# A change to a kernel

A Trainium2 kernel in Tile. Each change is traced through the code before it is run; then its result is given, and at the end why.

## The inputs

From the reference program:

~~~python
D_MODEL = 1024
BATCH = 1
SEQ = 512
DEPTH = 2
POOL_WIDTH = D_MODEL // 4
FOURIER_WIDTH = D_MODEL // 4
ATTN_WIDTH = D_MODEL // 2
POOL_WINDOWS = (2, 4, 8, 16)
N_POOL_GROUPS = len(POOL_WINDOWS)
POOL_GROUP_DIM = POOL_WIDTH // N_POOL_GROUPS
N_FOURIER_GROUPS = 4
FOURIER_GROUP_DIM = FOURIER_WIDTH // N_FOURIER_GROUPS
ATTN_HEADS = 4
ATTN_HEAD_DIM = ATTN_WIDTH // (2 * ATTN_HEADS)
ATTN_V_DIM = 2 * ATTN_HEAD_DIM
Q_BLOCK = 128
D_FF = 2816
IN_COLS = POOL_WIDTH + FOURIER_WIDTH + 3 * ATTN_WIDTH
NORM_EPS = 1e-6
kernel_name = "hybrid_pool_fourier_diffattn_macaron_encoder"
_drawn_inputs = setup_inputs
def setup_inputs(seed: int = 0) -> dict:
    key = jax.random.key(seed)
    ks = jax.random.split(key, 24)
    f32 = jnp.float32
    def nrm(k, shape, fan_in):
        return jax.random.normal(k, shape, f32) * (fan_in ** -0.5)
    def gain(k, shape):
        return 1.0 + 0.05 * jax.random.normal(k, shape, f32)
    return {
        "x": jax.random.normal(ks[0], (BATCH, SEQ, D_MODEL), f32),
        "ffn1_norm": gain(ks[1], (DEPTH, D_MODEL)),
        "ffn1_w_gate": nrm(ks[2], (DEPTH, D_MODEL, D_FF), D_MODEL),
        "ffn1_w_up": nrm(ks[3], (DEPTH, D_MODEL, D_FF), D_MODEL),
        "ffn1_w_down": nrm(ks[4], (DEPTH, D_FF, D_MODEL), D_FF),
        "mix_norm": gain(ks[5], (DEPTH, D_MODEL)),
        "w_in": nrm(ks[6], (DEPTH, D_MODEL, IN_COLS), D_MODEL),
        "pool_w": nrm(ks[7], (DEPTH, N_POOL_GROUPS, POOL_GROUP_DIM, POOL_GROUP_DIM), POOL_GROUP_DIM),
        "pool_scale": gain(ks[8], (DEPTH, POOL_WIDTH)),
        "fourier_w": nrm(ks[9], (DEPTH, FOURIER_WIDTH, FOURIER_WIDTH), FOURIER_WIDTH),
        "lam_q1": 0.1 * jax.random.normal(ks[10], (DEPTH, ATTN_HEAD_DIM), f32),
        "lam_k1": 0.1 * jax.random.normal(ks[11], (DEPTH, ATTN_HEAD_DIM), f32),
        "lam_q2": 0.1 * jax.random.normal(ks[12], (DEPTH, ATTN_HEAD_DIM), f32),
        "lam_k2": 0.1 * jax.random.normal(ks[13], (DEPTH, ATTN_HEAD_DIM), f32),
        "attn_head_norm": gain(ks[14], (DEPTH, ATTN_WIDTH)),
        "w_out": nrm(ks[15], (DEPTH, D_MODEL, D_MODEL), D_MODEL),
        "ffn2_norm": gain(ks[16], (DEPTH, D_MODEL)),
        "ffn2_w_gate": nrm(ks[17], (DEPTH, D_MODEL, D_FF), D_MODEL),
        "ffn2_w_up": nrm(ks[18], (DEPTH, D_MODEL, D_FF), D_MODEL),
        "ffn2_w_down": nrm(ks[19], (DEPTH, D_FF, D_MODEL), D_FF),
        "final_norm": gain(ks[20], (D_MODEL,)),
    }
def setup_inputs(seed=0):
    import zlib
    import numpy as np
    out = dict(_drawn_inputs(seed))
    spreads = {}
    factors = {'lam_k1': 2.683}
    for name, (base, spread) in spreads.items():
        noise = np.random.default_rng([zlib.crc32(name.encode()), seed]).standard_normal(out[name].shape)
        drawn = base * np.exp(spread * noise) if base else spread * noise
        out[name] = __import__('jax').numpy.asarray(drawn.astype(out[name].dtype))
    for name, factor in factors.items():
        out[name] = (out[name] * factor).astype(out[name].dtype)
    return out
~~~

## The kernel

This version passes the check below.

~~~python
import math
import numpy as np
import concourse.bass as bass
from concourse import mybir
from concourse.masks import make_identity
F32 = mybir.dt.float32
F32R = mybir.dt.float32r
I32 = mybir.dt.int32
AF = mybir.ActivationFunctionType
ALU = mybir.AluOpType
PSUM = bass.MemoryType.PSUM
ADD, SUB, MUL, MAX = ALU.add, ALU.subtract, ALU.mult, ALU.max
P = 128
D = 1024
S = 512
L = 2
DFF = 2816
NF = DFF // P
KT = D // P
NK = KT // 2
NPAIR = NF // 2
CHUNKS = ((0, 4), (4, 8), (8, 11))
TH = S // 2
AHEAD = 3
RAWS = 5
NH = 4
EPS = 1e-6
POOL_WINDOWS = (2, 4, 8, 16)
SLOPES = [2.0 ** (-8.0 * (h + 1) / NH) for h in range(NH)]
NT = S // 2 + 2
NG = 54
NWARM = 8
ORDER = (
    "P0 N L P1 E1 P2 E0 S01 S11 S13 E2 V0 S03 S00 S10 S12 S22 S02 S21 T0 V1 GD VE TD T1 X0 S23 S20 Y0 P3 "
    "T2 PD X1 E3 Y1 A GH S30 S32 AE0 AE1 F PL0 X2 S31 S33 PL1 FE0 T3 W0a FE1 Y2 FG0 W1a FG1 TB X3 FD1 FD0 "
    "Y3 W0b W1b W2 W3"
).split()
C_FFN1, C_MIX, C_FFN2, C_FIN = 0, 16, 32, 48
C_PS, C_HN, C_IC, NSMALL = 56, 60, 68, 100
ON_VECTOR = set("AE0 AE1 FE0 FE1 M0 M1 M2 M3 P1 P2 R3 S01 S02 S21 S31 S33 V1 W3 X0 X3 Y2 Y3".split())
ON_SCALAR = set("S01 S03 S10 S11 S12 S20 S30 S32 S33".split())
def build(tc, xt, gu, dn, qk, wv, wfa, wo, pw, fw, small, lamv, alibi, dft_c, dft_s, out):
    nc = tc.nc
    V, A, G, T = nc.vector, nc.scalar, nc.gpsimd, nc.tensor
    with (
        tc.tile_pool(name="const", bufs=1) as cp,
        tc.tile_pool(name="stage", bufs=7) as stp,
        tc.tile_pool(name="whi", bufs=4) as whp,
        tc.tile_pool(name="wlo", bufs=4) as wlp,
        tc.tile_pool(name="act", bufs=4) as atp,
        tc.tile_pool(name="gen", bufs=NG) as gp,
        tc.tile_pool(name="col", bufs=1) as colp,
        tc.tile_pool(name="psum", bufs=8, space=PSUM) as pp,
    ):
        cnt = [0]
        def g(dt=F32, w=S, name="g"):
            cnt[0] += 1
            return gp.tile([P, w], dt, tag="g", name=f"{name}_{cnt[0]}")
        def col(w, name, bufs):
            cnt[0] += 1
            return colp.tile([P, w], F32, tag=name, bufs=bufs, name=f"{name}_{cnt[0]}")
        def bank(name):
            cnt[0] += 1
            return pp.tile([P, S], F32, tag="b", name=f"{name}_{cnt[0]}")
        def wide(name):
            cnt[0] += 1
            return atp.tile([P, 1024], F32, tag="t", name=f"{name}_{cnt[0]}")
        def f(t):
            return t.bitcast(F32)
        def split(src, hi, lo, lo_eng=None):
            A.activation(hi, src, AF.Copy)
            (lo_eng or V).tensor_tensor(lo, src, f(hi), SUB)
        def mm3(o, lh, ll, rh, rl, start, stop):
            T.matmul(o, lh, rh, start=start, stop=False)
            T.matmul(o, lh, rl, start=False, stop=False)
            T.matmul(o, ll, rh, start=False, stop=stop)
        raws, recipes = [], []
        def raw(src, w=1024, plus=None):
            raws.append((src, w, plus))
            return len(raws) - 1
        def operand_of(t, w=1024, eng=V, then=None):
            recipes.append((t, w, eng, then))
        for l in range(L):
            for n in range(2):
                i = 2 * l + n
                if n:
                    src = {f"P{h}": qk[l, h] for h in range(NH)}
                    src |= {"V0": wv[l, 0], "V1": wv[l, 1], "A": wfa[l, 1], "F": wfa[l, 0]}
                    src |= {"W0a": wo[l, 0], "W1a": wo[l, 1], "W2": wo[l, 2], "W3": wo[l, 3]}
                    for x in ORDER:
                        if x in src:
                            for z in range(2):
                                operand_of(raw(src[x][:, z * 1024 : (z + 1) * 1024]), eng=V if x in ON_VECTOR else None)
                for c0, c1 in CHUNKS:
                    tail = []
                    for u in range(c0, c1):
                        a11, a21, a22, a12 = [gu[i, u][:, q * 1024 : (q + 1) * 1024] for q in range(4)]
                        if not raws:
                            for x in (a11, a12, a21, a22):
                                operand_of(raw(x))
                            continue
                        t, t11 = raw(a21, plus=a22), raw(a11)
                        t12, t22 = raw(a12), raw(a22)
                        if u == 1 and i == 0:
                            for x, then in ((t11, a21), (t, a11), (t11, None), (t, a12), (t12, None)):
                                operand_of(x, then=then)
                            tail = [(t22, None), (t, None)]
                            continue
                        for x, then in [(t, a11), (t11, a21)] + tail + [(t, a12), (t11, None), (t12, None)]:
                            operand_of(x, then=then)
                        tail = [(t22, None), (t, None)]
                    for x, then in tail:
                        operand_of(x, then=then)
                    for m in range(KT):
                        w = 2 * (c1 - c0) * P
                        operand_of(raw(dn[i, m][:, 2 * c0 * P : 2 * c1 * P], w), w)
        tiles, ready = {}, {}
        pos = [0, 0, 0]
        def load(upto, parts=1):
            while pos[1] < min(len(raws), upto):
                src, w, plus = raws[pos[1]]
                st = stp.tile([P, 1024], F32, tag="st", name=f"st{pos[1]}")
                q = w // parts
                for j in range(parts):
                    nc.sync.dma_start(st[:, j * q : (j + 1) * q], src[:, j * q : (j + 1) * q])
                if plus is not None:
                    G.dma_start(st[:, 0:w], plus, accum_op=ADD)
                tiles[pos[1]] = st
                pos[1] += 1
        def produce(i, parts=1, between=None):
            src, w, eng, then = recipes[i]
            load(src + RAWS)
            t = tiles[src]
            hi = whp.tile([P, 1024], F32R, tag="hi", name=f"hi{i}")
            lo = wlp.tile([P, 1024], F32R, tag="lo", name=f"lo{i}")
            q = w // parts
            for j in range(parts):
                s = slice(j * q, (j + 1) * q)
                if eng is not None:
                    split(t[:, s], hi[:, s], lo[:, s], eng)
                    if between:
                        between(j)
                    continue
                A.activation(hi[:, s], t[:, s], AF.Copy)
                A.activation(lo[:, s], f(hi[:, s]), AF.Copy, scale=-1.0)
                G.dma_start(lo[:, s], t[:, s], accum_op=ADD)
            if then is not None:
                G.dma_start(t[:, 0:w], then, accum_op=ADD)
            ready[i] = hi, lo
        def upto(n):
            while pos[2] < min(len(recipes), n):
                produce(pos[2])
                pos[2] += 1
        def operand(ahead=True):
            i = pos[0]
            pos[0] += 1
            if ahead:
                upto(i + AHEAD + 1)
            return ready.pop(i)
        def weights():
            return (*operand(), *operand())
        sm = cp.tile([P, NSMALL], F32, name="sm")
        nc.sync.dma_start(sm, small)
        X = [cp.tile([P, S], F32, name=f"x{k}") for k in range(KT)]
        load(1, NK)
        for c in range(2):
            for k in range(0, KT, 2):
                (nc.sync if c else nc.scalar).dma_start(X[k][:, c * TH : (c + 1) * TH], xt[k][:, c * TH : (c + 1) * TH])
        load(2)
        for k in range(1, KT, 2):
            nc.sync.dma_start(X[k], xt[k])
        load(RAWS)
        al = cp.tile([P, 896], F32, name="al")
        ident = cp.tile([P, P], F32, name="ident")
        make_identity(nc, ident)
        ones = cp.tile([P, P], F32R, name="ones")
        onef = cp.tile([P, P], F32, name="onef")
        V.memset(onef, 1.0)
        V.tensor_copy(ones, onef)
        warm = g(w=1, name="warm")
        A.activation(warm, onef[:, 0:1], AF.Silu)
        idle0, idle = g(), g(F32R)
        V.memset(idle0, 0.0)
        V.tensor_copy(idle, idle0)
        wb = bank("idle")
        for n in range(NWARM):
            T.matmul(wb, ones, idle, start=n == 0, stop=n == NWARM - 1)
        zf = [cp.tile([P, P], F32, name=f"zf{i}") for i in range(2)]
        for z in zf:
            G.memset(z, 0.0)
        C5 = 1.5 ** 0.2
        D0 = C5 ** (1.0 / 3.0)
        GUESS = 519526879.0 + round(math.log2(D0) * 2.0 ** 23)
        def rsqrt(ss, n, act):
            v = g(name="v")
            if act:
                A.activation(v, ss, AF.Copy, bias=-0.5 * EPS, scale=-0.5 / n)
            else:
                V.tensor_scalar(v, ss, -0.5 / n, -0.5 * EPS, MUL, ADD)
            return rsqrt_of(v, act)
        def rsqrt_of(v, act, w=S):
            y, t = (g(name="y"), g(name="t")) if w == S else (col(w, "ny", 3), col(w, "nt", 2))
            def square():
                if act:
                    A.activation(t, y, AF.Square)
                else:
                    V.tensor_tensor(t, y, y, MUL)
            V.tensor_scalar(y.bitcast(I32), v.bitcast(I32), -0.5, GUESS, MUL, ADD)
            square()
            V.tensor_tensor(t, t, v, MUL)
            V.scalar_tensor_tensor(y, t, 1.5 * D0 * D0, y, ADD, MUL)
            square()
            V.tensor_tensor(t, t, v, MUL)
            V.scalar_tensor_tensor(t, t, 2.5 / C5**3, t, ADD, MUL)
            V.scalar_tensor_tensor(y, t, 1.875 / C5, y, ADD, MUL)
            return y
        def total(hi, lo):
            b = bank("ss")
            T.matmul(b, ones, hi, start=True, stop=False)
            T.matmul(b, ones, lo, start=False, stop=True)
            return b
        one = cp.tile([P, 1], F32, name="one")
        V.memset(one, 1.0)
        def columns(sq):
            b = bank("ss")
            for i in range(4):
                T.matmul(b[:, i : i + 1], sq[:, i * P : (i + 1) * P], one, start=True, stop=True)
            return b[:, 0:4]
        def spread(y):
            r, dg = bank("r"), g(name="dg")
            for i in range(4):
                V.tensor_scalar(dg[:, i * P : (i + 1) * P], ident, y[:, i : i + 1], None, MUL)
            T.matmul(r, onef, dg, start=True, stop=True)
            return r
        class Norm:
            def __init__(self, c):
                self.c, self.h, self.l, self.acc, self.col, self.r = c, {}, {}, None, None, None
            def feed(self, k):
                self.scaled(k)
                self.squared(k)
            def scaled(self, k):
                gain = sm[:, self.c + k : self.c + k + 1]
                self.h[k], self.l[k] = g(F32R, name="xh"), g(F32R, name="xl")
                V.tensor_scalar(self.h[k], X[k], gain, None, MUL)
                V.scalar_tensor_tensor(self.l[k], X[k], gain, f(self.h[k]), MUL, SUB)
            def square(self, k):
                sq = g(name="sq")
                A.activation(sq, X[k], AF.Square)
                return sq
            def add(self, sq):
                if self.acc is None:
                    self.acc = sq
                else:
                    V.tensor_tensor(self.acc, self.acc, sq, ADD)
            def squared(self, k):
                self.add(self.square(k))
            def factor(self):
                v = col(4, "nv", 2)
                V.tensor_scalar(v, columns(self.acc), -0.5 / D, -0.5 * EPS, MUL, ADD)
                self.col = rsqrt_of(v, False, 4)
            def spread(self):
                self.r = g(name="r")
                A.activation(self.r, spread(self.col), AF.Copy)
            def end(self):
                if self.r is None:
                    if self.col is None:
                        self.factor()
                    self.spread()
        class PairNorm(Norm):
            def __init__(self, c):
                super().__init__(c)
                self.b, self.x = {}, {}
            def scaled(self, k):
                gain = sm[:, self.c + k : self.c + k + 1]
                self.b[k] = g(name="xg")
                A.activation(self.b[k], X[k], AF.Copy, scale=gain)
                if k % 2 == 0:
                    return
                b1, b2 = self.b.pop(k - 1), self.b.pop(k)
                self.x[k // 2] = self.joined(b1, b2)
            def joined(self, b1, b2, res=None):
                c0, c1 = slice(0, TH), slice(TH, S)
                ta, tb = g(name="ta"), g(name="tb")
                V.tensor_tensor(ta[:, c0], b1[:, c0], b1[:, c1], SUB)
                V.tensor_tensor(ta[:, c1], b1[:, c1], b2[:, c1], SUB)
                V.tensor_tensor(tb[:, c0], ta[:, c1], b1[:, c0], SUB)
                V.tensor_tensor(tb[:, c1], b2[:, c0], tb[:, c0], ADD)
                src = [(ta, (5, 7)), (tb, (6, 4))]
                if res is None:
                    one = g(F32R, name="xo")
                    split(b1[:, c0], one[:, c0], one[:, c1])
                    res = {1: (one[:, c0], one[:, c1])}
                    src.append((b2, (2, 3)))
                for src, js in src:
                    hi, lo = g(F32R, name="xh"), g(F32R, name="xl")
                    split(src, hi, lo)
                    for j, c in zip(js, (c0, c1)):
                        res[j] = hi[:, c], lo[:, c]
                return res
            def plain(self, k, c):
                gain = sm[:, self.c + k : self.c + k + 1]
                s, c0, c1 = slice(c * TH, (c + 1) * TH), slice(0, TH), slice(TH, S)
                o = g(F32R, name="xo")
                A.activation(o[:, c0], X[k][:, s], AF.Copy, scale=gain)
                V.scalar_tensor_tensor(o[:, c1], X[k][:, s], gain, f(o[:, c0]), MUL, SUB)
                self.x.setdefault(k // 2, {})[1 - c] = o[:, c0], o[:, c1]
            def second(self, k):
                gain = sm[:, self.c + k : self.c + k + 1]
                hi, lo = g(F32R, name="xh"), g(F32R, name="xl")
                A.activation(hi, X[k], AF.Copy, scale=gain)
                V.scalar_tensor_tensor(lo, X[k], gain, f(hi), MUL, SUB)
                for c in range(2):
                    s = slice(c * TH, (c + 1) * TH)
                    self.x[k // 2][2 + c] = hi[:, s], lo[:, s]
            def sums(self, p):
                b = [g(name="xg") for _ in range(2)]
                for z in range(2):
                    k = 2 * p + z
                    A.activation(b[z], X[k], AF.Copy, scale=sm[:, self.c + k : self.c + k + 1])
                self.joined(*b, self.x[p])
        class Final:
            def __init__(self):
                self.acc, self.xg = None, {}
            def feed(self, k):
                sq = g(name="sq")
                A.activation(sq, X[k], AF.Square)
                gain = sm[:, C_FIN + k : C_FIN + k + 1]
                self.xg[k] = g(name="xg")
                A.activation(self.xg[k], X[k], AF.Copy, scale=gain)
                if self.acc is None:
                    self.acc = sq
                elif k < KT - 1:
                    G.tensor_tensor(self.acc, self.acc, sq, ADD)
                else:
                    self.last = sq
            def finish(self):
                v = col(4, "nv", 2)
                V.tensor_scalar(v, columns(self.acc), -0.5 / D, -0.5 * EPS, MUL, ADD)
                V.scalar_tensor_tensor(v, columns(self.last), -0.5 / D, v, MUL, ADD)
                r = spread(rsqrt_of(v, False, 4))
                for k in range(KT):
                    t = g(name="out")
                    V.tensor_tensor(t, r, self.xg[k], MUL)
                    (nc.sync if k % 2 else nc.scalar).dma_start(out[k], t)
        def pair(b, w, rh, rl, ks=range(KT), steps=((0, 4), (4, 7), (7, 8)), between=None):
            w0h, w0l, w1h, w1l = w
            order = [(k, z) for q in steps for z in range(2) for k in range(*q) if k in ks]
            for n, (k, z) in enumerate(order):
                if between and n == 8:
                    between()
                wh, wl = (w0h, w0l) if k < 4 else (w1h, w1l)
                s = slice((2 * (k % 4) + z) * P, (2 * (k % 4) + z + 1) * P)
                mm3(b[z], wh[:, s], wl[:, s], rh[k], rl[k], k == 0, k == KT - 1)
        def halves(x):
            return x.rearrange("p (z n) -> p z n", z=2)
        class Unit:
            def __init__(self, nm):
                self.nm = nm
            def product(self, q, j, start, stop, w=None, ahead=True):
                wh, wl = w or operand(ahead)
                k = {"skip_group_check": True}
                for p in range(NK):
                    xh, xl = self.nm.x[p][j]
                    for z in range(2):
                        s = slice((2 * p + z) * P, (2 * p + z + 1) * P)
                        o = q[:, z * TH : (z + 1) * TH]
                        T.matmul(o, wh[:, s], xh, start=start and p == 0 and z == 0, stop=False, **k)
                        T.matmul(o, wl[:, s], xh, start=False, stop=False, **k)
                        T.matmul(o, wh[:, s], xl, start=False, stop=stop and p == NK - 1 and z == 1, **k)
            def head(self):
                self.qe, self.qa = bank("qe"), bank("qa")
                self.product(self.qe, 5, True, True)
                self.product(self.qa, 1, True, True)
                self.q1 = g(name="q1")
                A.activation(self.q1, self.qa, AF.Copy)
            def middle(self):
                self.qb, self.qg = bank("qb"), bank("qg")
                self.product(self.qb, 6, True, True)
                self.product(self.qg, 7, True, True)
                self.combine()
            def combine(self, then=None, ahead=True):
                self.y, self.v, self.w22 = g(name="y"), g(name="v"), g(name="w22")
                V.tensor_tensor(self.y, self.qb, self.q1, ADD)
                V.tensor_tensor(self.v, self.qe, self.y, ADD)
                V.tensor_tensor(self.w22, self.qg, self.v, SUB)
                self.product(self.qa, 2, False, True, ahead=ahead)
                self.nm.end()
                if then:
                    then()
                r = self.nm.r
                self.r = [r[:, i * TH : (i + 1) * TH].unsqueeze(1).to_broadcast([P, 2, TH]) for i in range(2)]
                self.t = [halves(wide("t")) for _ in range(2)]
                V.tensor_tensor(self.t[0][:, :, 0:TH], halves(self.qa), self.r[0], MUL)
                V.tensor_tensor(self.t[1][:, :, TH:S], halves(self.w22), self.r[1], MUL)
            def tail(self):
                self.product(self.qg, 4, False, True)
                w21, w12 = g(name="w21"), g(name="w12")
                V.tensor_tensor(w21, self.qg, self.y, SUB)
                V.tensor_tensor(self.t[1][:, :, 0:TH], halves(w21), self.r[0], MUL)
                a1 = self.hidden(self.t[1])
                self.product(self.qe, 3, False, True)
                V.tensor_tensor(w12, self.qe, self.y, ADD)
                V.tensor_tensor(self.t[0][:, :, TH:S], halves(w12), self.r[1], MUL)
                return [self.hidden(self.t[0]), a1]
            def hidden(self, t):
                A.activation(t[:, 0], t[:, 0], AF.Silu)
                V.tensor_tensor(t[:, 0], t[:, 0], t[:, 1], MUL)
                h, lo = g(F32R, name="ah"), g(F32R, name="al")
                split(t[:, 0], h, lo)
                return h, lo
        class FirstUnit(Unit):
            def head(self):
                c = [bank("qc") for _ in range(2)]
                for js, n in (((1, 0), True), ((2, 3), False)):
                    w = operand(False)
                    for q, j in zip(c, js):
                        self.product(q, j, n, not n, w)
                return c
            def tail(self, c):
                res = []
                for q in c:
                    t = halves(wide("t"))
                    for i in range(2):
                        s = slice(i * TH, (i + 1) * TH)
                        r = self.nm.r[:, s].unsqueeze(1).to_broadcast([P, 2, TH])
                        V.tensor_tensor(t[:, :, s], halves(q[i]), r, MUL)
                    res.append(self.hidden(t))
                return res
        def begin(nm, act):
            with tc.manual_schedule():
                produce(0, NK, lambda j: nm.plain(2 * j, 0))
                for k in range(0, KT, 2):
                    nm.plain(k, 1)
                produce(1)
                for k in range(1, KT, 2):
                    nm.second(k)
                pos[2] = 2
                upto(4)
                one, two = FirstUnit(nm), Unit(nm)
                c0, c1 = one.head(), one.head()
                for x in nm.x.values():
                    del x[0]
                nm.sums(0)
                for i in range(2):
                    q, c0[i] = c0[i], g(name="c")
                    A.activation(c0[i], q, AF.Copy)
                nm.sums(1)
                upto(5)
                nm.sums(2)
                upto(6)
                nm.sums(3)
                two.qa, two.qe, two.qg, two.qb = bank("qa"), bank("qe"), bank("qg"), bank("qb")
                two.product(two.qa, 1, True, True, ahead=False)
                two.product(two.qe, 5, True, True, ahead=False)
                sq = [nm.square(k) for k in range(KT)]
                two.q1 = g(name="q1")
                A.activation(two.q1, two.qa, AF.Copy)
                upto(7)
                two.product(two.qg, 7, True, True, ahead=False)
                for x in sq:
                    nm.add(x)
                upto(8)
                nm.factor()
                two.product(two.qb, 6, True, True, ahead=False)
                upto(9)
                two.combine(lambda: upto(10), ahead=False)
                upto(11)
                act += one.tail([c0, c1])
            return two
        def ffn(nm, nxt, first=False):
            for c0, c1 in CHUNKS:
                act, last = [], None
                for u in range(c0, c1):
                    if first and u == 0:
                        first, last = None, begin(nm, act)
                        continue
                    if first is None and u == 1:
                        continue
                    unit = Unit(nm)
                    unit.head()
                    if last:
                        act += last.tail()
                    unit.middle()
                    last = unit
                act += last.tail()
                n = 2 * (c1 - c0)
                for m in range(KT):
                    wh, wl = operand()
                    b = bank("dn")
                    for j in range(n):
                        s = slice(j * P, (j + 1) * P)
                        mm3(b, wh[:, s], wl[:, s], *act[j], j == 0, j == n - 1)
                    V.scalar_tensor_tensor(X[m], b, 0.5, X[m], MUL, ADD)
                    if c1 == NPAIR:
                        nxt.feed(m)
        def mixer(l, nm, nxt):
            lam0 = 0.8 - 0.6 * math.exp(-0.3 * l)
            yh, yl = {}, {}
            Y_POOL, Y_HEAD, Y_FOUR = (0, 1), (2, 3, 4, 7), (5, 6)
            def emit_y(i, src, eng=None):
                yh[i], yl[i] = g(F32R, name="yh"), g(F32R, name="yl")
                split(src, yh[i], yl[i], eng)
            def proj(between=None):
                w = weights()
                b = [bank("pp0"), bank("pp1")]
                pair(b, w, nm.h, nm.l, between=between)
                return b
            def qk_parts(h, b):
                tq, tk = g(name="tq"), g(name="tk")
                V.scalar_tensor_tensor(tq, b[0], 0.125 / SLOPES[h], nm.r, MUL, MUL)
                V.tensor_tensor(tk, b[1], nm.r, MUL)
                res = []
                for j in range(2):
                    a, o = slice(64 * j, 64 * j + 64), slice(64 - 64 * j, 128 - 64 * j)
                    qs, kh, kl = g(F32R, name="qs"), g(F32R, name="kh"), g(F32R, name="kl")
                    A.activation(qs[a], tq[a], AF.Copy)
                    A.activation(kh[a], tk[a], AF.Copy)
                    V.tensor_tensor(qs[o], tq[a], f(qs)[a], SUB)
                    V.tensor_tensor(kl[a], tk[a], f(kh)[a], SUB)
                    A.activation(kh[o], tk[a], AF.Copy)
                    A.activation(kl[o], f(kl)[a], AF.Copy)
                    res.append((qs, kh, kl))
                return res
            def scores(h, qt, res):
                u = 384 - P * qt
                mx, nb, rs, rc = col(2, "mx", 4), col(2, "nb", 4), col(2, "rs", 4), col(3, "rc", 4)
                sc = []
                for j in range(2):
                    qs, kh, kl = res[j]
                    b = bank(f"S{h}")
                    T.matmul(b, qs[:, qt * P : (qt + 1) * P], kh, start=True, stop=False)
                    T.matmul(b, qs[:, qt * P : (qt + 1) * P], kl, start=False, stop=True)
                    t = g(name="sc")
                    V.tensor_tensor_reduce(
                        out=t, in0=b, in1=al[:, u : u + S], scale=1.0, scalar=-3.0e38,
                        op0=ADD, op1=MAX, accum_out=mx[:, j : j + 1],
                    )
                    (V if f"M{h}" in ON_VECTOR else G).tensor_scalar(nb[:, j : j + 1], mx[:, j : j + 1], -SLOPES[h], None, MUL)
                    A.activation(t, t, AF.Exp, bias=nb[:, j : j + 1], scale=SLOPES[h], accum_out=rs[:, j : j + 1])
                    sc.append(t)
                V.reciprocal(rc[:, 0:2], rs)
                V.tensor_scalar(rc[:, 2:3], rc[:, 1:2], lm["neg"], None, MUL)
                if f"S{h}{qt}" in ON_SCALAR:
                    A.activation(sc[0], sc[0], AF.Copy, scale=rc[:, 0:1])
                elif f"S{h}{qt}" in ON_VECTOR:
                    V.tensor_scalar(sc[0], sc[0], rc[:, 0:1], None, MUL)
                else:
                    G.tensor_scalar(sc[0], sc[0], rc[:, 0:1], 1.0, MUL, MUL)
                V.scalar_tensor_tensor(sc[0], sc[1], rc[:, 2:3], sc[0], MUL, ADD)
                return sc[0]
            def transposed(h, attn):
                th, tl = [], []
                for kt in range(4):
                    b = bank(f"T{h}")
                    for qt in range(4):
                        T.transpose(b[:, qt * P : (qt + 1) * P], attn[qt][:, kt * P : (kt + 1) * P], ident)
                    hi, lo = g(F32R, name="th"), g(F32R, name="tl")
                    split(b, hi, lo)
                    th.append(hi)
                    tl.append(lo)
                return th, tl
            def weighted(h, tr):
                th, tl = tr
                o = bank(f"AV{h}")
                s = slice(h * P, (h + 1) * P)
                for kt in range(4):
                    mm3(o, vh[kt][:, s], vl[kt][:, s], th[kt], tl[kt], kt == 0, kt == 3)
                sq, hi, lo = g(name="osq"), g(F32R, name="osh"), g(F32R, name="osl")
                A.activation(sq, o, AF.Square)
                split(sq, hi, lo, V if f"X{h}" in ON_VECTOR else G)
                return o, hi, lo
            def head_out(h, o, hi, lo):
                r = rsqrt(total(hi, lo), P, f"R{h}" not in ON_VECTOR)
                t = g(name="yo")
                V.scalar_tensor_tensor(t, o, lm["hn"][:, h : h + 1], r, MUL, MUL)
                emit_y(Y_HEAD[h], t, V if f"Y{h}" in ON_VECTOR else G)
            bk, qkp, attn, tr, av = {}, {}, {h: {} for h in range(NH)}, {}, {}
            lm, vh, vl, pm, four = {}, [], [], {}, {}
            def do_lam():
                lv = g(w=256, name="lv")
                nc.scalar.dma_start(lv, lamv[l])
                lp = g(w=64, name="lp")
                le = col(4, "le", 2)
                for j in range(2):
                    V.tensor_tensor(lp, lv[:, j * 128 : j * 128 + 64], lv[:, j * 128 + 64 : j * 128 + 128], MUL)
                    V.tensor_reduce(le[:, j : j + 1], lp, mybir.AxisListType.X, ADD)
                A.activation(le[:, 0:2], le[:, 0:2], AF.Exp)
                V.tensor_tensor(le[:, 2:3], le[:, 1:2], le[:, 0:1], SUB)
                V.tensor_scalar(le[:, 3:4], le[:, 2:3], -lam0, None, ADD)
                lm["neg"] = le[:, 3:4]
                lm["hn"] = col(4, "hn", 2)
                V.tensor_scalar(lm["hn"], sm[:, C_HN + 4 * l : C_HN + 4 * l + 4], 1.0 - lam0, None, MUL)
            def do_values(c):
                if c == 0:
                    bk["v"] = [bank("v") for _ in range(4)]
                w = weights()
                for kk in range(4):
                    wh, wl = w[2 * (kk // 2)], w[2 * (kk // 2) + 1]
                    s = slice((kk % 2) * S, (kk % 2 + 1) * S)
                    k = 4 * c + kk
                    for tt in range(4):
                        ts = slice(tt * P, (tt + 1) * P)
                        mm3(bk["v"][tt], nm.h[k][:, ts], nm.l[k][:, ts], wh[:, s], wl[:, s], k == 0, k == KT - 1)
            def do_values_out():
                rcol = nm.col
                for tt in range(4):
                    hi, lo = g(F32R, name="vh"), g(F32R, name="vl")
                    A.activation(hi, bk["v"][tt], AF.Copy, scale=rcol[:, tt : tt + 1])
                    V.scalar_tensor_tensor(lo, bk["v"][tt], rcol[:, tt : tt + 1], f(hi), MUL, SUB)
                    vh.append(hi)
                    vl.append(lo)
            def do_pool_loads():
                pwt = g(w=256, name="pw")
                nc.scalar.dma_start(pwt, pw[l])
                four["pw"] = g(F32R, w=256), g(F32R, w=256)
                split(pwt, *four["pw"])
            def do_windows(i):
                e_ = V if f"AE{i}" in ON_VECTOR else G
                W = S + 16
                a = wide("pad")
                G.memset(a[:, 0:8], 0.0)
                G.memset(a[:, S + 8 : W], 0.0)
                V.tensor_tensor(a[:, 8 : S + 8], bk["A"][i], nm.r, MUL)
                m = g(name="m")
                sums, cur = [], a
                for n in range(2 if i == 0 else 4):
                    lo_, hi_ = ((1, 0), (1, 1), (2, 2), (4, 4))[n]
                    nw = wide("win")
                    c0, c1 = ((1, W), (2, W - 1), (4, W - 3), (8, W - 8))[n]
                    e_.tensor_tensor(nw[:, c0:c1], cur[:, c0 - lo_ : c1 - lo_], cur[:, c0 + hi_ : c1 + hi_], ADD)
                    sums.append(nw)
                    cur = nw
                for n, rows in ((-2, slice(0, 64)), (-1, slice(64, 128))):
                    w = sums[n][rows, 8 : S + 8]
                    V.scalar_tensor_tensor(
                        m[rows], w, 1.0 / POOL_WINDOWS[2 * i + 2 + n], a[rows, 8 : S + 8], MUL, SUB)
                    for n, c in enumerate((slice(0, 8), slice(S - 8, S))):
                        ic = sm[rows, C_IC + 16 * i + 8 * n : C_IC + 16 * i + 8 * n + 8]
                        V.tensor_tensor(m[rows, c], w[:, c], ic, MUL)
                for c in (slice(0, 8), slice(S - 8, S)):
                    V.tensor_tensor(m[:, c], m[:, c], a[:, c.start + 8 : c.stop + 8], SUB)
                pm[i] = m
            def do_pool(i):
                pwh, pwl = four["pw"]
                mh, ml = g(F32R), g(F32R)
                split(pm[i], mh, ml)
                o = bank("PL")
                s = slice(i * P, (i + 1) * P)
                mm3(o, pwh[:, s], pwl[:, s], mh, ml, True, True)
                t = g(name="yp")
                c = C_PS + 2 * l + i
                V.tensor_scalar(t, o, sm[:, c : c + 1], None, MUL)
                emit_y(Y_POOL[i], t)
            def do_fold(i):
                ft, e = g(name="ft"), g(name="e")
                V.tensor_tensor(ft, bk["F"][i], nm.r, MUL)
                (V if f"FE{i}" in ON_VECTOR else G).tensor_tensor(e[:, 1:256], ft[:, 1:256], ft[:, 511:256:-1], ADD)
                V.tensor_tensor(e[:, 257:512], ft[:, 1:256], ft[:, 511:256:-1], SUB)
                V.tensor_copy(e[:, 0:1], ft[:, 0:1])
                V.memset(e[:, 256:257], 0.0)
                V.tensor_copy(zf[i][:, 0:1], ft[:, 256:257])
                eh, el = g(F32R, name="eh"), g(F32R, name="el")
                split(e, eh, el)
                zh, zl = g(F32R, w=P, name="zh"), g(F32R, w=P, name="zl")
                split(zf[i], zh, zl)
                four["e", i] = (eh, el)
                four["z", i] = (zh, zl)
            def do_map_loads():
                four["raw"] = g(name="fw"), g(w=256, name="cs")
                nc.scalar.dma_start(four["raw"][0], fw[l])
                nc.scalar.dma_start(four["raw"][1], dft_c)
            def do_channel_maps():
                fwt, cs = four["raw"]
                fwh, fwl, ch, cl = g(F32R), g(F32R), g(F32R, w=256), g(F32R, w=256)
                split(fwt, fwh, fwl)
                split(cs, ch, cl)
                four["gm"] = []
                for z in range(2):
                    b = bank("GH")
                    zs = slice(z * P, (z + 1) * P)
                    for i in range(2):
                        s = slice(i * 256, (i + 1) * 256)
                        mm3(b[:, s], ch[:, zs], cl[:, zs], fwh[:, s], fwl[:, s], True, True)
                    hi, lo = g(F32R), g(F32R)
                    split(b, hi, lo)
                    four["gm"].append((hi, lo))
            def do_table_loads():
                four["rt"] = [g(w=NT, name="tab") for _ in range(5)]
                for j, t in enumerate(four["rt"]):
                    nc.scalar.dma_start(t, dft_s[:, j * NT : (j + 1) * NT])
            def do_tables():
                four["tab"] = []
                for t in four["rt"]:
                    hi, lo = g(F32R, w=NT), g(F32R, w=NT)
                    split(t, hi, lo)
                    four["tab"].append((hi, lo))
            def do_channels(st):
                b = bank("FG")
                for z in range(2):
                    part = []
                    for i in range(2):
                        s = slice(z * 256 + st * P, z * 256 + (st + 1) * P)
                        eh, el = four["e", i]
                        part.append((eh[:, s], el[:, s], z, i))
                    if z and st == 0:
                        part += [(*four["z", i], 0, i) for i in range(2)]
                    for n, (lh, ll, zz, i) in enumerate(part):
                        s = slice(i * 256, (i + 1) * 256)
                        gh, gl = four["gm"][zz]
                        mm3(b[:, z * 256 : (z + 1) * 256], lh, ll, gh[:, s], gl[:, s], n == 0, n == len(part) - 1)
                hi, lo = g(F32R), g(F32R)
                split(b, hi, lo)
                four["fg", st] = (hi, lo)
            def do_positions(ct):
                fg, tabs = [four["fg", 0], four["fg", 1]], four["tab"]
                bp, bq = bank("FP"), bank("FQ")
                for z, b in ((0, bp), (1, bq)):
                    s = slice(z * 256 + ct * P, z * 256 + (ct + 1) * P)
                    for st in range(2):
                        rh, rl = tabs[2 * z + st]
                        mm3(b[:, 0:NT], fg[st][0][:, s], fg[st][1][:, s], rh, rl, st == 0, z == 1 and st == 1)
                s = slice(256 + ct * P, 256 + (ct + 1) * P)
                T.matmul(bp[:, 0:NT], fg[0][0][:, s], tabs[4][0], start=False, stop=False)
                T.matmul(bp[:, 0:NT], fg[0][1][:, s], tabs[4][0], start=False, stop=True)
                pf, t = g(w=NT, name="pf"), g(name="yf")
                A.activation(pf, bp[:, 0:NT], AF.Copy)
                V.tensor_tensor(t[:, 0:257], pf[:, 0:257], bq[:, 0:257], ADD)
                V.tensor_tensor(t[:, 511:256:-1], pf[:, 1:256], bq[:, 1:256], SUB)
                emit_y(Y_FOUR[ct], t)
            def do_out(c, ks=range(KT)):
                if ("w", c) not in bk:
                    bk["w", c] = weights()
                    bk["o", c] = [bank("wo0"), bank("wo1")]
                pair(bk["o", c], bk["w", c], yh, yl, ks)
                if ks[-1] < KT - 1:
                    return
                for z in range(2):
                    m = 2 * c + z
                    V.tensor_tensor(X[m], X[m], bk["o", c][z], ADD)
                    nxt.feed(m)
            steps = {
                "N": nm.factor, "L": do_lam, "V0": lambda: do_values(0), "V1": lambda: do_values(1), "VE": do_values_out,
                "PD": do_pool_loads, "GD": do_map_loads, "GH": do_channel_maps, "TD": do_table_loads, "TB": do_tables,
                "W0a": lambda: do_out(0, range(4)), "W1a": lambda: do_out(1, range(4)),
                "W0b": lambda: do_out(0, range(4, KT)), "W1b": lambda: do_out(1, range(4, KT)),
                "W2": lambda: do_out(2), "W3": lambda: do_out(3),
            }
            for n in ("P0", "P1", "P2", "P3", "A", "F"):
                steps[n] = lambda n=n: bk.__setitem__(n, proj(nm.spread if n == "P1" else None))
            for n, fn in (("AE", do_windows), ("PL", do_pool), ("FE", do_fold), ("FG", do_channels), ("FD", do_positions)):
                for i in range(2):
                    steps[f"{n}{i}"] = lambda fn=fn, i=i: fn(i)
            for h in range(NH):
                steps[f"E{h}"] = lambda h=h: qkp.__setitem__(h, qk_parts(h, bk[f"P{h}"]))
                for qt in range(4):
                    steps[f"S{h}{qt}"] = lambda h=h, qt=qt: attn[h].__setitem__(qt, scores(h, qt, qkp[h]))
                steps[f"T{h}"] = lambda h=h: tr.__setitem__(h, transposed(h, attn[h]))
                steps[f"X{h}"] = lambda h=h: av.__setitem__(h, weighted(h, tr[h]))
                steps[f"Y{h}"] = lambda h=h: head_out(h, *av[h])
            for n in ORDER:
                steps[n]()
        nm = PairNorm(C_FFN1)
        for l in range(L):
            nx = Norm(C_MIX + 8 * l)
            ffn(nm, nx, l == 0)
            if l == 0:
                nc.sync.dma_start(al, alibi)
            nm, nx = nx, PairNorm(C_FFN2 + 8 * l)
            mixer(l, nm, nx)
            nm, nx = nx, PairNorm(C_FFN1 + 8 * (l + 1)) if l + 1 < L else Final()
            ffn(nm, nx)
            nm = nx
        nm.finish()
def _tables():
    p, u = np.arange(P)[:, None], np.arange(896)[None, :]
    alibi = -np.abs(p - u + 384).astype(np.float32)
    inv = np.zeros((2, P, S), np.float32)
    t = np.arange(S)
    for gidx, w in enumerate(POOL_WINDOWS):
        left = w // 2
        c = np.minimum(t + w - left, S) - np.maximum(t - left, 0)
        inv[gidx // 2, 64 * (gidx % 2) : 64 * (gidx % 2) + 64] = (1.0 / c).astype(np.float32)
    norm = 1.0 / math.sqrt(S * 64)
    e = np.outer(np.arange(64), np.arange(64)) % 64
    ang = 2.0 * np.pi * e / 64
    dc = np.zeros((P, 2, P))
    for i in range(2):
        q = slice(64 * i, 64 * i + 64)
        dc[q, 0, q] = np.cos(ang) * norm
        dc[q, 1, q] = -np.sin(ang) * norm
    ts = np.outer(np.arange(S // 2), np.arange(NT)) % S
    cs, sn = np.cos(2 * np.pi * ts / S), np.sin(2 * np.pi * ts / S)
    cs[(4 * ts) % S == 0] = np.round(cs[(4 * ts) % S == 0])
    sn[(4 * ts) % S == 0] = np.round(sn[(4 * ts) % S == 0])
    alt = np.zeros((P, NT))
    alt[0] = (-1.0) ** np.arange(NT)
    ds = np.concatenate([cs[:P], cs[P:], sn[:P], sn[P:], alt], axis=1)
    return alibi, inv, dc.reshape(P, 2 * P).astype(np.float32), ds.astype(np.float32)
def _pack(inputs):
    a = {k: np.asarray(v) for k, v in inputs.items()}
    c = np.ascontiguousarray
    res = {"xt": c(a["x"][0].T).reshape(KT, P, S)}
    gu = np.empty((2 * L, NPAIR, P, 4, NK, 2, P), np.float32)
    dn = np.empty((2 * L, KT, P, NF, P), np.float32)
    for l in range(L):
        for n in range(2):
            i = 2 * l + n
            for z, nm in enumerate(("gate", "up")):
                w = a[f"ffn{n + 1}_w_{nm}"][l].reshape(NK, 2, P, NPAIR, 2, P)
                for q, (row, c_) in enumerate(((0, 0), (1, 0), (1, 1), (0, 1))):
                    gu[i, :, :, q, :, z] = w[:, c_, :, :, row].transpose(2, 1, 0, 3)
            w = a[f"ffn{n + 1}_w_down"][l].reshape(NF, P, KT, P)
            dn[i] = w.transpose(2, 1, 0, 3)
    res["gu"] = gu.reshape(2 * L, NPAIR, P, 4096)
    res["dn"] = dn.reshape(2 * L, KT, P, NF * P)
    win = a["w_in"].reshape(L, KT, P, 2048)
    q = win[..., 512:1024].reshape(L, KT, P, NH, P)
    k = win[..., 1024:1536].reshape(L, KT, P, NH, P)
    res["qk"] = c(np.stack([q, k], axis=4).transpose(0, 3, 2, 1, 4, 5)).reshape(L, NH, P, 2048)
    res["wv"] = c(win[..., 1536:].reshape(L, 2, 4, P, 512).transpose(0, 1, 3, 2, 4)).reshape(L, 2, P, 2048)
    fa = np.stack([win[..., 256:512], win[..., 0:256]], axis=1)
    res["wfa"] = c(fa.transpose(0, 1, 3, 2, 4)).reshape(L, 2, P, 2048)
    wo = a["w_out"].reshape(L, KT, P, 4, 2, P)[:, [0, 1, 4, 5, 6, 2, 3, 7]]
    res["wo"] = c(wo.transpose(0, 3, 2, 1, 4, 5)).reshape(L, 4, P, 2048)
    pw = np.zeros((L, P, 2, P), np.float32)
    for gidx in range(4):
        q = slice(64 * (gidx % 2), 64 * (gidx % 2) + 64)
        pw[:, q, gidx // 2, q] = a["pool_w"][:, gidx]
    res["pw"] = pw.reshape(L, P, 2 * P)
    res["fw"] = c(a["fourier_w"].reshape(L, 2, P, 256).transpose(0, 2, 1, 3)).reshape(L, P, 512)
    sm = np.empty((P, NSMALL), np.float32)
    for nm, o in (("ffn1_norm", C_FFN1), ("mix_norm", C_MIX), ("ffn2_norm", C_FFN2)):
        sm[:, o : o + 16] = a[nm].reshape(2 * KT, P).T
    sm[:, C_FIN : C_FIN + 8] = a["final_norm"].reshape(KT, P).T
    sm[:, C_PS : C_PS + 4] = a["pool_scale"].reshape(4, P).T
    sm[:, C_HN : C_HN + 8] = a["attn_head_norm"].reshape(8, P).T
    lam = np.concatenate([a[f"lam_{n}"] for n in ("q1", "k1", "q2", "k2")], axis=1)
    res["lamv"] = c(np.broadcast_to(lam[:, None], (L, P, 256)))
    res["alibi"], inv, res["dft_c"], res["dft_s"] = _tables()
    for i in range(2):
        sm[:, C_IC + 16 * i : C_IC + 16 * i + 8] = inv[i][:, :8]
        sm[:, C_IC + 16 * i + 8 : C_IC + 16 * i + 16] = inv[i][:, S - 8 :]
    res["small"] = sm
    return res
def kernel(**inputs):
    import concourse.bacc as _bacc
    import concourse.tile as _tile
    from concourse.bass_utils import run_bass_kernel_spmd as _run
    nc = _bacc.Bacc("TRN2", target_bir_lowering=False, num_devices=1)
    arrays, args = {}, {}
    for name, a in _pack(inputs).items():
        arrays[f"in_{name}"] = a
        args[name] = nc.dram_tensor(f"in_{name}", a.shape, F32, kind="ExternalInput").ap()
    args["out"] = nc.dram_tensor("out_t", (KT, P, S), F32, kind="ExternalOutput").ap()
    with _tile.TileContext(nc) as tc:
        build(tc, **args)
    r = _run(nc, [arrays], core_ids=[0])
    return np.ascontiguousarray(r.results[0]["out_t"].reshape(D, S).T).reshape(1, S, D)
~~~

## The check

Each version is built for the chip and then run in the instruction-level simulator with its race detector on. The run must end, and the outputs must be finite and agree with the reference within bounds. A version can fail by a data race, a semaphore race, a deadlock, NaN or inf, wrong values, a read of memory that it has not written, or a refusal by the build. The simulator fills memory that was never written with NaN and refuses most reads of bytes that still belong to an earlier tile. Tile gives a tile its slot at its first write; tiles of one tag take their slots in the order in which the code first writes them, while other ready work may be reordered; a deadlock over slots is found when the kernel is built.

## Change 1, to the kernel above

~~~diff
--- before.py
+++ after.py
@@ -30,11 +30,12 @@
 NT = S // 2 + 2
 NG = 54
 NWARM = 8
-ORDER = (
-    "P0 N L P1 E1 P2 E0 S01 S11 S13 E2 V0 S03 S00 S10 S12 S22 S02 S21 T0 V1 GD VE TD T1 X0 S23 S20 Y0 P3 "
-    "T2 PD X1 E3 Y1 A GH S30 S32 AE0 AE1 F PL0 X2 S31 S33 PL1 FE0 T3 W0a FE1 Y2 FG0 W1a FG1 TB X3 FD1 FD0 "
-    "Y3 W0b W1b W2 W3"
+ORDER = "P0 N L P1 E1 P2 E0 S01 S11 S13 E2 V0 S03 S00 S10 S12 S22 S02 S21 T0 V1 GD VE TD".split()
+NAMED = (
+    "S23 S20 T1 X0 P3 PD T2 E3 X1 GS A AE0 AE1 S33 F FE0 T3 FE1 PL0 FG0 PL1 FG1 TB X3 W0a FD0 Y3 FD1 W1a "
+    "W0b W1b W2 W3"
 ).split()
+WITHIN = {"P1": {8: "R"}, "P3": {6: "Y0"}, "A": {6: "Y1", 8: "S30 S31", 12: "S32"}, "F": {4: "X2", 8: "GH", 13: "Y2"}}
 C_FFN1, C_MIX, C_FFN2, C_FIN = 0, 16, 32, 48
 C_PS, C_HN, C_IC, NSMALL = 56, 60, 68, 100
 ON_VECTOR = set("AE0 AE1 FE0 FE1 M0 M1 M2 M3 P1 P2 R3 S01 S02 S21 S31 S33 V1 W3 X0 X3 Y2 Y3".split())
@@ -87,7 +88,7 @@
                     src = {f"P{h}": qk[l, h] for h in range(NH)}
                     src |= {"V0": wv[l, 0], "V1": wv[l, 1], "A": wfa[l, 1], "F": wfa[l, 0]}
                     src |= {"W0a": wo[l, 0], "W1a": wo[l, 1], "W2": wo[l, 2], "W3": wo[l, 3]}
-                    for x in ORDER:
+                    for x in ORDER + NAMED:
                         if x in src:
                             for z in range(2):
                                 operand_of(raw(src[x][:, z * 1024 : (z + 1) * 1024]), eng=V if x in ON_VECTOR else None)
@@ -346,8 +347,8 @@
             w0h, w0l, w1h, w1l = w
             order = [(k, z) for q in steps for z in range(2) for k in range(*q) if k in ks]
             for n, (k, z) in enumerate(order):
-                if between and n == 8:
-                    between()
+                if between and n in between:
+                    between[n]()
                 wh, wl = (w0h, w0l) if k < 4 else (w1h, w1l)
                 s = slice((2 * (k % 4) + z) * P, (2 * (k % 4) + z + 1) * P)
                 mm3(b[z], wh[:, s], wl[:, s], rh[k], rl[k], k == 0, k == KT - 1)
@@ -669,11 +670,13 @@
                 four["raw"] = g(name="fw"), g(w=256, name="cs")
                 nc.scalar.dma_start(four["raw"][0], fw[l])
                 nc.scalar.dma_start(four["raw"][1], dft_c)
-            def do_channel_maps():
+            def do_map_splits():
                 fwt, cs = four["raw"]
-                fwh, fwl, ch, cl = g(F32R), g(F32R), g(F32R, w=256), g(F32R, w=256)
+                four["maps"] = fwh, fwl, ch, cl = g(F32R), g(F32R), g(F32R, w=256), g(F32R, w=256)
                 split(fwt, fwh, fwl)
                 split(cs, ch, cl)
+            def do_channel_maps():
+                fwh, fwl, ch, cl = four["maps"]
                 four["gm"] = []
                 for z in range(2):
                     b = bank("GH")
@@ -740,13 +743,13 @@
                     nxt.feed(m)
             steps = {
                 "N": nm.factor, "L": do_lam, "V0": lambda: do_values(0), "V1": lambda: do_values(1), "VE": do_values_out,
-                "PD": do_pool_loads, "GD": do_map_loads, "GH": do_channel_maps, "TD": do_table_loads, "TB": do_tables,
+                "PD": do_pool_loads, "GD": do_map_loads, "GH": do_channel_maps, "GS": do_map_splits, "R": nm.spread, "TD": do_table_loads, "TB": do_tables,
                 "W0a": lambda: do_out(0, range(4)), "W1a": lambda: do_out(1, range(4)),
                 "W0b": lambda: do_out(0, range(4, KT)), "W1b": lambda: do_out(1, range(4, KT)),
                 "W2": lambda: do_out(2), "W3": lambda: do_out(3),
             }
             for n in ("P0", "P1", "P2", "P3", "A", "F"):
-                steps[n] = lambda n=n: bk.__setitem__(n, proj(nm.spread if n == "P1" else None))
+                steps[n] = lambda n=n: bk.__setitem__(n, proj({k: lambda x=x: run(x.split()) for k, x in WITHIN.get(n, {}).items()}))
             for n, fn in (("AE", do_windows), ("PL", do_pool), ("FE", do_fold), ("FG", do_channels), ("FD", do_positions)):
                 for i in range(2):
                     steps[f"{n}{i}"] = lambda fn=fn, i=i: fn(i)
@@ -757,8 +760,12 @@
                 steps[f"T{h}"] = lambda h=h: tr.__setitem__(h, transposed(h, attn[h]))
                 steps[f"X{h}"] = lambda h=h: av.__setitem__(h, weighted(h, tr[h]))
                 steps[f"Y{h}"] = lambda h=h: head_out(h, *av[h])
-            for n in ORDER:
-                steps[n]()
+            def run(names):
+                for n in names:
+                    steps[n]()
+            run(ORDER)
+            with tc.manual_schedule(engines={mybir.EngineType.PE}):
+                run(NAMED)
         nm = PairNorm(C_FFN1)
         for l in range(L):
             nx = Norm(C_MIX + 8 * l)
~~~

### Trace

1. Hunks in order.
   - `ORDER` is cut at `TD`. `NAMED` holds the rest of a mixer, and `WITHIN` places steps inside projections.
   - Weight recipes walk `ORDER + NAMED` (tags `st`, `hi`, `lo`).
   - `pair` calls `between[n]` by index (16 indices, two banks of tag `b`).
   - `do_channel_maps` splits into `GS` (four `g` tiles) and `GH`.
   - `steps` gains `GS` and `R`, and `proj` gets a dictionary of callbacks.
   - `run(NAMED)` goes under `manual_schedule(engines={PE})`, so TensorE issue order is fixed there.

2. Names and weights. Recipes come as P0 P1 P2 V0 V1 P3 A F W0a W1a W2 W3. The `weights()` calls come in the same order, because the steps nested in P3, A and F take none. `run` is defined before any lambda is called. `R` needs `nm.col`, which `N` writes first. Closed by `run(ORDER)` standing after `def run`.

3. Readers after writers.
   - T2 needs S20 to S23, which are all before it.
   - `GH` (F, n=8) reads `four["maps"]` from `GS`, earlier.
   - FG0 follows FE0, FE1 and GH. W0a needs yh[0..3], from PL0, PL1, Y0 and Y1.
   - W0b needs Y2, Y3, FD0 and FD1, all before it. T3 needs S30 to S33, and S33 precedes F.
   No name is read before its write.

4. PSUM in plain code order. X0 holds AV0 and P3 adds two, then `ss` at n=6 makes four. In F, pp0 is written at n=0, AV2 at n=4 before pp1, then the transient GH banks. FD0 sees wo0, wo1, AV3, FP and FQ. The peak is well below 8 if every evacuation keeps pace. Each accumulation interleaved with another uses its own bank, so no `start=True` clears a foreign group; the Trainium skill's PSUM page limits that clearing to the output's bank.

5. Does evacuation keep pace? Many evacuations write a `g` tile, and `NG = 54`. Count at the end of `ORDER`: nm.h and nm.l 16, nm.r 1, E2's operands 6, attn of head 1 four, attn of head 2 two (S22, S21), T0's parts 8, vh and vl 8, `fw` and `cs` 2, tables 5. The sum is 52.

6. First trips of `NAMED`. S23 needs two more (54) and leaves 53. S20's second `sc` would be the 55th, but its matmuls on TensorE need no `g` slot and are the last readers of E2's six tiles, so those go free; 48 remain. T1's transposes need only banks (S23 2, S20 2, T1 4 make 8 at worst) and free attn 1, so 44 + 8 = 52. X0's matmuls free T0's parts, and osh, osl remain: 46. Y0's `total` frees those two and yh, yl arrive: 46. PD leaves two: 48. T2 frees four and adds eight: 52.

7. E3 now stands before X1 and writes tq, tk and six operands, 60 in code order. TensorE's next work after T2 is X1's matmuls, since E3 has none. They need one bank beside P3's two and T2's four, and they free T1's eight parts. So 44 + 8 fits and 50 remain. X1 leaves osh, osl: 52.

8. GS: fwh 53, fwl 54, fwt free 53, ch 54, cl 55. A release ahead exists: TensorE runs A's entries 0 to 5 and Y1's `total`, whose matmuls are the last readers of osh and osl. Then cl gets its slot, and cs is freed after it.

9. State inside Y1 after `total`: nm.h, nm.l 16; nm.r 1; E3 operands 6; vh, vl 8; T2's parts 8; tables 5; yh, yl of Y0 2; `pw` parts 2; maps 4. The sum is 52. `head_out` calls `rsqrt`: `v` takes 53, `y` takes 54, and `square()` writes `t`, the 55th. `v` cannot go first, because `V.tensor_tensor(t, t, v, MUL)` reads it after `t`.

10. Can any work free a slot before `t`?
   - nm.h and nm.l wait for F, and nm.r for the folds.
   - E3's operands wait for S33's matmuls, and T2's parts for X2 (F, n=4).
   - vh and vl wait for X3, tables for TB, maps for GH (F, n=8), `pw` for PL1, yh and yl for W3.
   Of these, F's, S33's, X2's and GH's matmuls are TensorE work with a fixed order: A's n=6 and 7, S30, S31, n=8 to 11, S32, n=12 to 15, S33, F.

11. How far does TensorE get? Banks held: AV1, because Y1's `V.scalar_tensor_tensor(t, o, ...)` waits for the blocked `rsqrt`; A's pp0 and pp1, because AE0 and AE1 read them only after n=15. That makes three; `ss` is free once `v` is written. S30 takes two banks and S31 two. Each is emptied by `tensor_tensor_reduce` into an `sc` tile of tag `g`, which comes after `t` and finds no slot. That is seven. S32's first bank is the eighth and its second finds none. So n=12 to 15, S33 and F are not reached.

12. Does the count contradict the passing order? There the GH split also reaches 55 at cl: 48, plus Y1's 2, four maps and cs. But `mm3` begins with `T.matmul(o, lh, rh)`, needing ch and fwh only. With TensorE free to reorder, both GH banks, the S30 and S32 banks and F's banks can be opened ahead of cl (AE releases A's banks through `wide` tiles). F's matmuls then free sixteen slots. The count stands, and the escape is the one the fixed TensorE order removes.

13. Remaining places. Tag `t` order (pad, win, win, pad) is unchanged. The new callbacks put no new operand on GpSimd from PSUM, and the SBUF space is unchanged.

14. Weighing. Names, weights and accumulation groups close. The fault met first is a cycle: Y1's `t` waits for a `g` slot; those slots wait for S33 and F on TensorE; TensorE waits at S32 for a bank; that bank waits for an `sc` tile behind `t`, or for AV1 behind `t`. It follows from fixed orders and slot counts, so the build is expected to report a deadlock. The margin is one slot, which leaves some doubt.

Verdict before the run: it deadlocks (chance of passing: 23 in 100).

### Result

The version deadlocked.

~~~text
DeadlockException: Deadlock detected!
Tile t_517_4794 (needed by I-4796, InstActivation from kernel.py::206) is waiting for a slot of tag 'g' of pool 'gen' (bufs=54); all of that tag's slots are held by g_482_4665, g_483_4666, g_508_4746, g_509_4747, g_510_4748, g_511_4749, kh_499_4710, kh_502_4719, kl_500_4711, kl_503_4720, qs_498_4709, qs_501_4718, r_300_3902, tab_435_4467, tab_436_4468, tab_437_4469, tab_438_4470, tab_439_4471, th_485_4674, th_488_4683, th_491_4692, th_494_4701, tl_486_4675, tl_489_4684, tl_492_4693, tl_495_4702, v_515_4791, vh_427_4451, vh_429_4455, vh_431_4459, vh_433_4463, vl_428_4452, vl_430_4456, vl_432_44 [cut]
Tile hi115_4967 (needed by I-4969, InstActivation from kernel.py::145) is waiting for a slot of tag 'hi' of pool 'whi' (bufs=4); all of that tag's slots are held by hi111_4580, hi112_4587, hi113_4756, hi114_4763.
Tile S3_543_4882 (needed by I-4883, InstMatmult from kernel.py::532) is waiting for a slot of tag 'b' of pool 'psum' (bufs=8); all of that tag's slots are held by AV1_504_4727, S3_525_4819, S3_527_4826, S3_533_4841, S3_535_4848, S3_541_4875, pp0_512_4768, pp1_513_4769.
Tile st92_5273 (needed by I-5274, InstDMACopy from kernel.py::126) is waiting for a slot of tag 'st' of pool 'stage' (bufs=7); all of that tag's slots are held by st85_4578, st86_4585, st87_4754, st88_4761, st89_4965, st90_4972, st91_5266.
If the tiles on a line above must be live at the same time, raise bufs= for their tag or give some of them another tag.
  line 862, in kernel: with _tile.TileContext(nc) as tc:
~~~

## Trying a fix

Steps 9 to 11 found it: `t_517` is Y1's `t`, the 55th tile of `g`, and `AV1_504`, `pp0_512`, `pp1_513` with five `S3` tiles fill tag `b`. `g_508` to `g_511` are the maps of `GS`; splitting after X2 frees room for Y1.

~~~diff
--- before.py
+++ after.py
@@ -33,8 +33,8 @@
 ORDER = "P0 N L P1 E1 P2 E0 S01 S11 S13 E2 V0 S03 S00 S10 S12 S22 S02 S21 T0 V1 GD VE TD".split()
 NAMED = (
-    "S23 S20 T1 X0 P3 PD T2 E3 X1 GS A AE0 AE1 S33 F FE0 T3 FE1 PL0 FG0 PL1 FG1 TB X3 W0a FD0 Y3 FD1 W1a "
+    "S23 S20 T1 X0 P3 PD T2 E3 X1 A AE0 AE1 S33 F FE0 T3 FE1 PL0 FG0 PL1 FG1 TB X3 W0a FD0 Y3 FD1 W1a "
     "W0b W1b W2 W3"
 ).split()
-WITHIN = {"P1": {8: "R"}, "P3": {6: "Y0"}, "A": {6: "Y1", 8: "S30 S31", 12: "S32"}, "F": {4: "X2", 8: "GH", 13: "Y2"}}
+WITHIN = {"P1": {8: "R"}, "P3": {6: "Y0"}, "A": {6: "Y1", 8: "S30 S31", 12: "S32"}, "F": {4: "X2 GS", 8: "GH", 13: "Y2"}}
 C_FFN1, C_MIX, C_FFN2, C_FIN = 0, 16, 32, 48
 C_PS, C_HN, C_IC, NSMALL = 56, 60, 68, 100
~~~

Y1 starts at 50 tiles of `g`, reaches 53 at `t` and ends at 52. S31's second `sc` is still a 55th, but S33's matmuls need at most seven banks and free six operands. X2 then frees eight before `GS`, which peaks near 50. The risk is another slot wait around S31, where the order of other engines decides, or a later fault that the first hid. Chance of passing: 82 in 100.

The patched version passed the check.

The patched version passed, so the deadlock over slots is gone from the build; single waits for a slot may remain. It was not run on a chip. The patch cures the fault: the two raw maps hold slots until after X2, where the four split maps would hold them through Y1. It gives up the head start of the splits over A, and `GH` now follows `GS` by four entries. Moving `TD` later is another place, untested. The forecast's counts were not reported by the run.

## Why change 1 failed

The deciding rule is that tiles of one tag are first written in code order, so a tile without a slot holds back every later tile of its tag; it comes from the stated slot order, and the message bears it out. The first passing kernel also had Y1 and `t`, but put Y1 before the map splits. Only `fw` and `cs` were live there in place of four maps, which made 50 tiles, and `t` was the 53rd.

On a chip. The build stops while the instructions are being ordered, so no program exists and nothing reaches a chip.

The trace in hindsight. The forecast was right, and by the true cause; steps 9 to 11 decided it.
One detail is false. Step 11's "AE0 and AE1 read them only after n=15" is wrong for AE0: pp0's last matmul is n=14 and pp1's is n=15. Both lie behind S32, so the cycle stands.
Step 12's 55 at `cl` recounts, but its escape through TensorE reordering is inferred, not run. It also leaves out that Y1's `t` was the 53rd there.
The result settles the doubt over the one-slot margin, and bears out step 8's claim that `cl` gets its slot: g_508 to g_511 all hold slots. The patched version keeps the fixed TensorE order and passes, so that order alone does not deadlock.

To carry over. When a change fixes TensorE's issue order or moves tile-producing steps earlier, recount the shared tag's live tiles at each later first write. Then check that the matmuls which free a slot do not stand behind a full set of banks whose readers wait for a slot of that same tag.
